# A change to a kernel

A Trainium2 kernel in raw Bass. Each change is traced through the code before it is run; then its result is given, and at the end why.

## The inputs

From the reference program:

~~~python
D_MODEL = 1024
BATCH = 1
SEQ = 2048
DEPTH = 2
EPS = 1e-6
GLA_HEADS = 4
GLA_DK = 64
GLA_DV = 128
GLA_GATE_RANK = 16
GLA_TAU = 16.0
GLA_CHUNK = 64
GLA_WIDTH = GLA_HEADS * GLA_DV
MLA_HEADS = 4
MLA_Q_RANK = 256
MLA_KV_RANK = 128
MLA_NOPE = 128
MLA_ROPE = 64
MLA_V = 128
MLA_QBLOCK = 128
MLA_WIDTH = MLA_HEADS * MLA_V
ROPE_THETA = 10000.0
SG_GROUPS = 8
SG_WIDTH = 2 * D_MODEL
SG_CHUNK = 128
N_EVEN = (DEPTH + 1) // 2
N_ODD = DEPTH // 2
EVEN_SPLITS = (GLA_HEADS * GLA_DK, GLA_HEADS * GLA_DK, GLA_WIDTH, GLA_GATE_RANK, GLA_GATE_RANK, GLA_WIDTH,
               MLA_Q_RANK, MLA_KV_RANK, MLA_ROPE, MLA_WIDTH)
EVEN_IN = sum(EVEN_SPLITS)
ODD_IN = 3 * SG_WIDTH
kernel_name = "hybrid_gla_mla_gmlp_encoder"
_drawn_inputs = setup_inputs
def setup_inputs(seed: int = 0) -> dict:
    key = jax.random.key(seed)
    ks = jax.random.split(key, 32)
    nrm = lambda k, shape, s: jax.random.normal(k, shape, jnp.float32) * s
    gain = lambda k, shape: 1.0 + nrm(k, shape, 0.02)
    D = D_MODEL
    x = nrm(ks[0], (BATCH, SEQ, D), 1.0)
    c = nrm(ks[1], (BATCH, D), 1.0)
    positions = jnp.arange(SEQ, dtype=jnp.int32)[None, :] + jax.random.randint(ks[2], (BATCH, 1), 0, 1024, jnp.int32)
    return {
        "x": x,
        "c": c,
        "positions": positions,
        "w_mod": nrm(ks[3], (DEPTH, D, 3 * D), 0.5 * D ** -0.5),
        "b_mod": nrm(ks[4], (DEPTH, 3 * D), 0.1),
        "g_pre": gain(ks[5], (DEPTH, D)),
        "g_post": gain(ks[6], (DEPTH, D)),
        "w_in_e": nrm(ks[7], (N_EVEN, D, EVEN_IN), D ** -0.5),
        "gla_w_gate_f": nrm(ks[8], (N_EVEN, GLA_GATE_RANK, GLA_HEADS * GLA_DK), GLA_GATE_RANK ** -0.5),
        "gla_b_gate_f": nrm(ks[9], (N_EVEN, GLA_HEADS * GLA_DK), 0.5),
        "gla_w_gate_b": nrm(ks[10], (N_EVEN, GLA_GATE_RANK, GLA_HEADS * GLA_DK), GLA_GATE_RANK ** -0.5),
        "gla_b_gate_b": nrm(ks[11], (N_EVEN, GLA_HEADS * GLA_DK), 0.5),
        "gla_g_norm": gain(ks[12], (N_EVEN, GLA_DV)),
        "mla_g_q": gain(ks[13], (N_EVEN, MLA_Q_RANK)),
        "mla_w_uq": nrm(ks[14], (N_EVEN, MLA_Q_RANK, MLA_HEADS * (MLA_NOPE + MLA_ROPE)), MLA_Q_RANK ** -0.5),
        "mla_g_kv": gain(ks[15], (N_EVEN, MLA_KV_RANK)),
        "mla_w_ukv": nrm(ks[16], (N_EVEN, MLA_KV_RANK, MLA_HEADS * (MLA_NOPE + MLA_V)), MLA_KV_RANK ** -0.5),
        "w_out_e": nrm(ks[17], (N_EVEN, GLA_WIDTH + MLA_WIDTH, D), (GLA_WIDTH + MLA_WIDTH) ** -0.5),
        "w_in_o": nrm(ks[18], (N_ODD, D, ODD_IN), D ** -0.5),
        "sg_g_norm": gain(ks[19], (N_ODD, SG_WIDTH)),
        "sg_b_norm": nrm(ks[20], (N_ODD, SG_WIDTH), 0.02),
        "sg_w_s": nrm(ks[21], (N_ODD, SG_GROUPS, SG_CHUNK, SG_CHUNK), SG_CHUNK ** -0.5),
        "sg_b_s": 1.0 + nrm(ks[22], (N_ODD, SG_GROUPS, SG_CHUNK), 0.1),
        "w_out_o": nrm(ks[23], (N_ODD, SG_WIDTH, D), SG_WIDTH ** -0.5),
    }
def setup_inputs(seed=0):
    import zlib
    import numpy as np
    out = dict(_drawn_inputs(seed))
    spreads = {}
    factors = {'g_pre': 3.381,
     'g_post': 6.079,
     'gla_g_norm': 8.0,
     'mla_g_q': 8.0,
     'mla_g_kv': 8.0,
     'sg_g_norm': 8.0,
     'sg_b_norm': 8.0,
     'sg_b_s': 2.708}
    for name, (base, spread) in spreads.items():
        noise = np.random.default_rng([zlib.crc32(name.encode()), seed]).standard_normal(out[name].shape)
        drawn = base * np.exp(spread * noise) if base else spread * noise
        out[name] = __import__('jax').numpy.asarray(drawn.astype(out[name].dtype))
    for name, factor in factors.items():
        out[name] = (out[name] * factor).astype(out[name].dtype)
    return out
~~~

## The kernel

This version passes the check below. Parts that the changes do not touch are left out, as marked.

~~~python
from contextlib import ExitStack
import numpy as np
import concourse.bass as bass
from concourse import mybir
F32 = mybir.dt.float32
F32R = mybir.dt.float32r
I32 = mybir.dt.int32
ALU = mybir.AluOpType
ACT = mybir.ActivationFunctionType
AX = mybir.AxisListType.X
ds = bass.ds
P = 128
D = 1024
S = 2048
KD = D // P
NT = S // P
NB = S // 512
EPS = 1e-6
TAU = 16.0
GH, DK, DV, RANK = 4, 64, 128, 16
MH, NOPE, ROPE, MV = 4, 128, 64, 128
# ... lines 22 to 31 left out
T_GA, T_GK, T_GQ, T_GV, T_CQ, T_CKV, T_GZ, T_MZ = 0, 1, 2, 5, 9, 11, 12, 16
O_RKR = 2 * RANK
N_TILES = 20
# ... lines 35 to 39 left out
def emit(nc, a, out):
    def scratch(name, shape):
        return nc.dram_tensor(name, shape, F32, kind="Internal").ap()
    projT = scratch("projT", (N_TILES, P, S))
    cumT = scratch("cumT", (4, P, S))
# ... lines 45 to 47 left out
    gla_vs = scratch("gla_vs", (NT, P, GH * DV + 2 * DV))
    gla_a = scratch("gla_a", (NT, P, GH, P))
    sg_v = scratch("sg_v", (S, SGW))
    sgT = scratch("sgT", (CT, P, S))
    with ExitStack() as ctx:
        def sem(name):
            return ctx.enter_context(nc.semaphore(name))
        def at(name, off, shape, dt=F32):
            return nc.alloc_sbuf_tensor_at(name, shape, dt, offset=off)
        K = 1024
        base = (nc.sbuf_base + 63) // 64 * 64
        ident = at("ident", base, [P, P])
        ones = at("ones", base + 512, [P, P])
# ... lines 61 to 72 left out
        X0 = H0 + 128 * K
# ... lines 74 to 90 left out
        PS = ctx.enter_context(nc.psum_tensor("PS", [P, 8, 512], F32))
# ... lines 92 to 187 left out
        def norm_act(act, m):
# ... lines 189 to 191 left out
            if k % 2 == 0:
# ... lines 193 to 197 left out
                act.activation(hTh[:, k, b], PS[:, h_bank(m), :], ACT.Identity, bias=mod_b[:, l, k:k + 1],
                               scale=mod_a[:, l, k:k + 1]).then_inc(s_hh, 1)
# ... lines 200 to 255 left out
        s_wlo = sem("s_wlo")
        s_pb = sem("s_pb")
        s_pev = sem("s_pev")
# ... lines 259 to 278 left out
        NBLK = 4 * N_TILES
# ... lines 280 to 371 left out
        gtots = at("gtots", X0 + 69 * K + 320, [P, 4, NT])
# ... lines 373 to 379 left out
        s_gm = sem("s_gm")
# ... lines 381 to 386 left out
        NG = 8
# ... lines 388 to 430 left out
        def gates_dve(dve, i):
            bank = 2 + 2 * (i % 2)
# ... lines 433 to 472 left out
        s_lk = [sem("s_lk%d" % s) for s in range(4)]
# ... lines 474 to 478 left out
        s_mm = sem("s_mm")
        s_ma = sem("s_ma")
        s_mb = sem("s_mb")
        s_las = [sem("s_las0"), sem("s_las1")]
        NU = 2 * NT
        def level_fe(sp, t, p):
            s, tok = t % 2 * 2 + p, slice(t * P, (t + 1) * P)
# ... lines 486 to 493 left out
        def level_kq(sp, t, p):
            s, tok = t % 2 * 2 + p, slice(t * P, (t + 1) * P)
# ... lines 496 to 501 left out
        def level_store(sp, y):
            t, p = y // 2, y % 2
            sp.wait_ge(s_ma, 5 * y + 5)
            sp.wait_ge(s_mb, y + 1)
            sp.dma_start(gla_a[t, :, 2 * p:2 * p + 2, :], l_att[:, p, :, :]).then_inc(s_las[p], 16)
# ... lines 507 to 535 left out
        def level_pe(pe, y):
            t, p = y // 2, y % 2
            pe.wait_ge(s_mq, y + 1)
            if t:
                pe.wait_ge(s_mm, y - 1)
                pe.wait_ge(s_mb, y - 1)
            pe.sem_inc(s_mlb, 1)
            for l in range(NLV + 1):
                o = (l - 1) % (NLV + 1) * HB
                for b in range(2):
                    mine = slice(HB * b, HB * b + HB)
                    its = slice(HB * (1 - b), HB * (2 - b)) if l == 0 else mine
                    for h in range(2):
                        r = slice(DK * h, DK * h + DK)
                        kk = xa[r, p, 0, l, mine] if l < NLV else l_kq[r, t % 2 * 2 + p, 0, mine]
                        qq = xa[r, p, 1, l, its] if l < NLV else l_kq[r, t % 2 * 2 + p, 1, its]
                        mm = pe.matmul(PS[mine, 2 + 2 * p + h, o:o + HB], kk, qq, start=True, stop=True)
            mm.then_inc(s_mlv, 1)
        def level_sums(dve, y):
            t, p = y // 2, y % 2
            x = tmp_l[:, :, :]
            dve.wait_ge(s_mlv, y + 1)
            if y:
                dve.wait_ge(s_ma, 5 * y)
            dve.tensor_tensor(x, PS[:, 2 + 2 * p:4 + 2 * p, 0:NLV * HB], gmask[:, :].unsqueeze(1).broadcast_to([P, 2, NLV * HB]),
                              ALU.mult).then_inc(s_mm, 1)
            dve.wait_ge(s_mm, y + 1)
            dve.tensor_tensor(x[:, :, 0:3 * HB], x[:, :, 0:3 * HB], x[:, :, 3 * HB:6 * HB], ALU.add).then_inc(s_ma, 1)
            dve.wait_ge(s_ma, 5 * y + 1)
            dve.tensor_tensor(x[:, :, 0:HB], x[:, :, 0:HB], x[:, :, HB:2 * HB], ALU.add).then_inc(s_ma, 1)
            dve.tensor_tensor(x[:, :, 2 * HB:3 * HB], x[:, :, 2 * HB:3 * HB], x[:, :, 6 * HB:7 * HB], ALU.add).then_inc(s_ma, 1)
            dve.wait_ge(s_ma, 5 * y + 3)
            if t:
                dve.wait_ge(s_las[p], 16 * t)
            for b in range(2):
                mine = slice(HB * b, HB * b + HB)
                dve.tensor_tensor(l_att[mine, p, :, mine], x[mine, :, 0:HB], x[mine, :, 2 * HB:3 * HB], ALU.add).then_inc(s_ma, 1)
        def level_across(act, y):
            t, p = y // 2, y % 2
            act.wait_ge(s_mm, y + 1)
            if t:
                act.wait_ge(s_las[p], 16 * t)
            for b in range(2):
                mine = slice(HB * b, HB * b + HB)
                op = act.activation(l_att[mine, p, :, HB * (1 - b):HB * (2 - b)], PS[mine, 2 + 2 * p:4 + 2 * p, NLV * HB:4 * P],
                                    ACT.Copy)
            op.then_inc(s_mb, 1)
# ... lines 583 to 596 left out
        s_bvs = sem("s_bvs")
        s_bss = [sem("s_bss0"), sem("s_bss1")]
# ... lines 599 to 643 left out
        def back_state(dve, n):
# ... lines 645 to 648 left out
            for p in range(2):
                dve.scalar_tensor_tensor(st[:, 1 - n % 2, p, :], st[:, n % 2, p, :], gtot[:, 2 + p, NT - 1 - n:NT - n],
                                         PS[:, 6, (2 + p) * DV:(3 + p) * DV], ALU.mult, ALU.add).then_inc(s_bs, 1)
# ... lines 652 to 662 left out
        def back_contribution(pe, n):
# ... lines 664 to 667 left out
            for h in range(GH):
                r = slice(DK * (h % 2), DK * (h % 2) + DK)
                mm = pe.matmul(PS[r, 6, (2 + h // 2) * DV:(3 + h // 2) * DV], kfT[:, h * DK:(h + 1) * DK],
                               vv[:, h * DV:(h + 1) * DV], start=True, stop=True)
            mm.then_inc(s_bc, 1)
        Y_BACK = NU - NT
        def proj_sp(sp):
# ... lines 675 to 688 left out
            for y in range(NU):
                j, n = 16 + 2 * y, y - Y_BACK
                if y and y % 2 == 0 and j // 4 + 2 < N_TILES:
# ... lines 692 to 698 stand in the diff
                if y == 0:
                    for tp in ((0, 1), (1, 0)):
# ... lines 701 to 708 left out
                if y >= 3:
                    level_store(sp, y - 3)
                if y + 3 < NU:
# ... lines 712 to 715 left out
        def proj_act(act):
# ... lines 717 to 720 left out
            for y in range(NU):
                j, n = 16 + 2 * y, y - Y_BACK
                proj_evict(act, j)
                level_exp(act, y)
                if n >= 0:
# ... lines 726 to 738 stand in the diff
                gates_dve(dve, i)
            for y in range(NU):
# ... lines 741 to 748 left out
                if y >= 2:
                    level_sums(dve, y - 2)
                if n == -2:
                    back_start(dve)
# ... lines 753 to 763 stand in the diff
                gates_pe(pe, i)
            for y in range(NU):
# ... lines 766 to 769 left out
                proj_block(pe, j + 1)
                if n >= 0 and n + 1 < NT:
# ... lines 772 to 795 stand in the diff
        krh = at("krh", M0 + 95 * K, [P, S], F32R)
        krs = at("krs", M0 + 95 * K, [P, S])
# ... lines 798 to 801 left out
        cq32 = at("cq32", M0 + 127 * K, [P, 2, S])
        cql = at("cql", M0 + 127 * K, [P, 2, S], F32R)
        cqh = at("cqh", M0 + 143 * K, [P, 2, S], F32R)
        wq = at("wq", M0 + 79 * K, [P, 2, D])
# ... lines 806 to 808 left out
        cosb = at("cosb", M0 + 171 * K, [P, 2, 512])
        sinb = at("sinb", M0 + 175 * K, [P, 2, 512])
        turns = at("turns", M0 + 179 * K, [P, 512])
# ... lines 812 to 821 stand in the diff
        s_ang = sem("s_ang")
        s_sin, E_sin = s_gl, 2 * NG
# ... lines 824 to 826 left out
        s_pw = sem("s_pw")
# ... lines 828 to 830 left out
        s_psq = sem("s_psq")
# ... lines 832 to 843 left out
        s_ml = [sem("s_ml%d" % s) for s in range(4)]
        s_msx = sem("s_msx")
        s_mqf = sem("s_mqf")
        s_mkf = sem("s_mkf")
        s_mkt = sem("s_mkt")
        s_mkT = sem("s_mkT")
# ... lines 850 to 856 left out
        s_mor = sem("s_mor")
        s_mog = sem("s_mog")
# ... lines 859 to 865 stand in the diff
        Q_ORD = {n: o for o, n in enumerate(Q_COL)}
        NOPE_USE, ROT_USE, SWAP_USE = (1, 3, 6, 9), (4, 7), (5, 8)
        LAT_USES = {1: ((0,), (1,)), 2: ((2, 3), (4,)), 3: ((5,), (6, 7)), 4: ((8,), (9,))}
        N_ANG = 11
# ... lines 870 to 874 left out
        def lat_load(sp, tb):
            if tb >= 2:
                sp.wait_ge(s_pl[tb % 2], 32)
            sp.dma_start(cq32[:, :, blk(tb)], projT[T_CQ:T_CQ + 2, :, blk(tb)].rearrange("n p c -> p n c")).then_inc(s_pl[tb % 2], 16)
            sp.dma_start(ck32[:, blk(tb)], projT[T_CKV, :, blk(tb)]).then_inc(s_pl[tb % 2], 16)
# ... lines 880 to 891 stand in the diff
                    src = O_RKR + ROPE // 2 * ((half + r) % 2)
                    sp.dma_start(dst[half * 32:half * 32 + 32, :], projT[T_GA, src:src + 32, :]).then_inc(s_krl, 16)
# ... lines 894 to 904 left out
        def lat_sp(sp, t):
            if t in POS_AT:
                pos_load(sp, POS_AT[t])
# ... lines 908 to 914 left out
        def lat_weights_act(act):
            act.wait_ge(s_rot, 48)
            act.wait_ge(s_pw, 16)
            for k in range(2):
                act.activation(wqh[:, k, :], wq[:, k, :], ACT.Identity, bias=zero[:, 0:1], scale=mcol[:, 3 + k:4 + k]).then_inc(s_pwh, 1)
        def lat_weights_dve(dve):
            dve.wait_ge(s_rot, 48)
            for k in range(2):
                dve.wait_ge(s_pwh, k + 1)
                dve.scalar_tensor_tensor(wql[:, k, :], wq[:, k, :], mcol[:, 3 + k:4 + k], wqh[:, k, :].bitcast(F32),
                                         ALU.mult, ALU.subtract).then_inc(s_pwl, 1)
        def lat_act(act, t):
            tb, ph = t // 4, t % 4
            if ph == 0 and 1 <= tb:
                act.wait_ge(s_krd, E_krd + 4 * (tb - 1) + 3)
                act.activation(krh[:, blk(tb - 1)], kr32[:, blk(tb - 1)], ACT.Copy).then_inc(s_ph, 1)
            if t == 0:
                lat_weights_act(act)
            if ph == 0 and tb < NB:
# ... lines 934 to 949 stand in the diff
                act.wait_ge(s_pn, tb + 1)
                act.activation(ckh[:, blk(tb)], ck32[:, blk(tb)], ACT.Copy).then_inc(s_ph, 1)
            if t == 5:
                act.wait_ge(s_pkv, E_pkv + 16)
                act.activation(wkh[:, :, :], wkv[:, :, 0:NOPE], ACT.Copy).then_inc(s_pwh, 1)
        def lat_evict(act, t):
            if 2 <= t:
# ... lines 957 to 961 left out
                act.activation(nst[:, m % 2, :], PS[:, l_bank(n), :], ACT.Copy).then_inc(s_qa, 1)
        def lat_dve(dve, t):
# ... lines 964 to 966 left out
            if ph == 0 and 1 <= tb:
                b = blk(tb - 1)
                dve.wait_ge(s_ph, 3 * tb)
                dve.tensor_tensor(krl[:, b], kr32[:, b], krh[:, b].bitcast(F32), ALU.subtract).then_inc(s_krd, 1)
            if ph == 0 and tb < NB:
                b = blk(tb)
                dve.wait_ge(s_ph, 3 * tb + 1)
                dve.wait_ge(s_psq, 2 * tb + 2)
                dve.tensor_tensor(cql[:, :, b], cq32[:, :, b], cqh[:, :, b].bitcast(F32), ALU.subtract).then_inc(s_plo, 1)
            if ph == 1 and tb < NB:
                r = slice(4 * tb, 4 * tb + 4)
                dve.wait_ge(s_pss, tb + 1)
                dve.tensor_scalar(rq2[:, 0, r], PS[:, l_bank(0), 0:4], 1.0 / QR / SM_SCALE ** 2, EPS / SM_SCALE ** 2, ALU.mult,
                                  ALU.add).then_inc(s_pr, 1)
                dve.tensor_scalar(rq2[:, 1, r], PS[:, l_bank(0), 4:8], 1.0 / KVR, EPS, ALU.mult, ALU.add).then_inc(s_pr, 1)
# ... lines 982 to 985 left out
            if ph == 3 and tb < NB:
# ... lines 987 to 989 left out
                dve.wait_ge(s_sin, E_sin + 3 * tb + 3)
                dve.tensor_tensor(kr32[:, b], kr32[:, b], cosb[:, tb % 2, :], ALU.mult).then_inc(s_krd, 1)
                dve.tensor_tensor(krs[:, b], krs[:, b], sinb[:, tb % 2, :], ALU.mult).then_inc(s_krd, 1)
                dve.wait_ge(s_krd, E_krd + 4 * tb + 2)
                dve.tensor_tensor(kr32[:, b], kr32[:, b], krs[:, b], ALU.add).then_inc(s_krd, 1)
                dve.wait_ge(s_ph, 3 * tb + 2)
                dve.tensor_tensor(ckl[:, b], ck32[:, b], ckh[:, b].bitcast(F32), ALU.subtract).then_inc(s_plo, 1)
# ... lines 997 to 999 left out
            if 1 <= t <= NT:
                tb, ph = lat_phase(t)
                r = ph - 3
                if r >= 0:
# ... lines 1004 to 1007 left out
                    elif tb:
                        dve.wait_ge(s_qd, 6 * tb)
                    dve.tensor_tensor(rsw[:, r, :], PS[:, l_bank(n), :], sinb[:, tb % 2, :], ALU.mult).then_inc(s_qd, 1)
                    dve.wait_ge(s_qd, 6 * tb + 3 * r + 2)
                    dve.tensor_tensor(rst[:, r, :], rst[:, r, :], rsw[:, r, :], ALU.add).then_inc(s_qd, 1)
                if 0 <= r + 1 < 2:
# ... lines 1014 to 1017 left out
                    dve.wait_ge(s_sin, E_sin + 3 * tb + 3)
                    dve.tensor_tensor(rst[:, r, :], PS[:, l_bank(n), :], cosb[:, tb % 2, :], ALU.mult).then_inc(s_qd, 1)
        def lat_angle(pool, tb, k):
            magic = float(np.float32(1.5 * 2 ** 23))
            c1 = 6.28125
# ... lines 1023 to 1055 stand in the diff
                        lat_angle(pool, tb, k)
            if t % 4 == 1 and t // 4 < NB:
# ... lines 1058 to 1061 left out
        def lat_pe(pe, t, part):
# ... lines 1063 to 1065 left out
            for n in LAT_USES[ph][part]:
                bank = PS[:, l_bank(n), :]
                if n == 0 and tb:
                    pe.wait_ge(s_qd, 6 * tb - 1)
                elif n in (1, 3, 5, 8):
                    pe.wait_ge(s_qa, 4 * tb + (1, 3, 5, 8).index(n))
                elif n == 2:
                    pe.wait_ge(s_pr, 2 * tb + 2)
                elif n == 4:
                    pe.wait_ge(s_pn, tb + 1)
                elif n in (6, 7, 9):
                    pe.wait_ge(s_qd, 6 * tb + {6: 1, 7: 2, 9: 4}[n])
                if n == 0:
                    pe.wait_ge(s_psq, 2 * tb + 2)
# ... lines 1080 to 1087 stand in the diff
                    for u in range(4):
                        mm = pe.matmul(bank[:, u * P:(u + 1) * P], rq2[:, 1, 4 * tb + u:4 * tb + u + 1].broadcast_to([P, P]),
                                       ident[:, :], start=True, stop=True)
                    mm.then_inc(s_prb, 1)
                else:
# ... lines 1093 to 1096 left out
                    c = slice(Q_COL[n] * P, (Q_COL[n] + 1) * P)
                    for k in range(2):
                        pe.matmul(bank, wqh[:, k, c], cqh[:, k, blk(tb)], start=(k == 0), stop=False)
                        pe.matmul(bank, wqh[:, k, c], cql[:, k, blk(tb)], start=False, stop=False)
                        mm = pe.matmul(bank, wql[:, k, c], cqh[:, k, blk(tb)], start=False, stop=(k == 1))
                    mm.then_inc(s_qp, 1)
        def o_bank(t):
# ... lines 1104 to 1149 stand in the diff
            load_z(2)
# ... lines 1151 to 1156 stand in the diff
                if t >= 2:
                    store(t - 2)
                    if t + 2 < NT:
# ... lines 1160 to 1182 stand in the diff
                    act.wait_ge(s_mss, t)
                act.activation(osq[:, :], PS[:, o_bank(t), :], ACT.Square).then_inc(s_mos, 1)
            def rstd(t):
                act.wait_ge(s_mrb, t + 1)
# ... lines 1187 to 1209 stand in the diff
                s = t % 4
                dve.wait_ge(s_msx, t * 5 + 5)
                if t >= 2:
# ... lines 1213 to 1221 stand in the diff
                    dve.wait_ge(s_mo, t)
                    dve.wait_ge(s_ms, 2 * t)
                for p in range(2):
                    dve.scalar_tensor_tensor(m_st[:, 1 - t % 2, p, :], m_st[:, t % 2, p, :], gtot[:, p, t:t + 1],
                                             PS[:, 7, p * DV:(p + 1) * DV], ALU.mult, ALU.add).then_inc(s_ms, 1)
            def mean(t):
# ... lines 1228 to 1230 left out
                dve.tensor_scalar(ocol[:, t % 2, :], PS[:, n_bank(t), 0:GH], 1.0 / (DK * DV), EPS, ALU.mult, ALU.add
                                  ).then_inc(s_mrr, 1)
            def normed(t):
                dve.wait_ge(s_mor, t + 1)
                if t >= 2:
                    dve.wait_ge(s_mst[t % 2], 16 * (t // 2))
# ... lines 1237 to 1242 stand in the diff
                if t + 1 < NT:
                    q_states(t + 1)
# ... lines 1245 to 1249 left out
        def main_pool(pool):
            def k_state(t):
# ... lines 1252 to 1265 stand in the diff
                    rstd(t - 1)
                if t + 1 < NT:
                    k_state(t + 1)
                if t >= 2:
# ... lines 1270 to 1279 stand in the diff
                pe.wait_ge(s_mkf, t + 1)
                if t:
                    pe.wait_ge(s_mkT, t)
                for p in range(2):
                    mm = pe.transpose(PS[:, 6, p * P:(p + 1) * P], m_kf[:, t % 2, p, :], ident[:, :])
# ... lines 1285 to 1314 stand in the diff
            def spread(t):
                pe.wait_ge(s_mrr, 2 * t + 2)
                for h in range(GH):
                    mm = pe.matmul(PS[:, n_bank(t), h * P:(h + 1) * P], ocol[:, t % 2, h:h + 1].broadcast_to([P, P]), ident[:, :],
# ... lines 1319 to 1324 stand in the diff
                lat_pe(pe, t, 0)
                if t:
# ... lines 1327 to 1329 left out
                if t + 1 < NT:
                    turn(t + 1)
# ... lines 1332 to 1356 left out
        def piece_pe(pe, h, n, bank):
# ... lines 1358 to 1363 left out
            else:
                for t in range(4):
                    tok, o = slice((4 * n - 16 + t) * P, (4 * n - 15 + t) * P), PS[:, bank, t * P:(t + 1) * P]
# ... lines 1367 to 1436 left out
        def attn_pe(pe):
# ... lines 1438 to 1448 left out
            def turn(N, u, c):
# ... lines 1450 to 1463 left out
            def values(h, I, c):
# ... lines 1465 to 1468 left out
                for k in range(4 * c, 4 * c + 4):
                    o, tok = PS[:, 6, 0:2 * P], slice(k * P, (k + 1) * P)
# ... lines 1471 to 1474 left out
            def step(h, i, fill):
                I = i + h * NP_
                first = isinstance(i, int) and i == 0
                for u in range(2):
                    N = i * 2 + (h * NT + u)
# ... lines 1480 to 1533 left out
        def attn_act(act):
            def exps(N, i, u, b):
# ... lines 1536 to 1538 left out
                act.activation(pb_[:, u, blk(b)], PS[:, b, :], ACT.Exp, bias=nm[:, u:u + 1],
                               scale=rq2[:, 0, ds(i * 2 + u, 1)], accum_out=rs4[:, u, b:b + 1]).then_inc(s_exp, 1)
# ... lines 1541 to 1545 left out
            def step(h, i, fill):
                I = i + h * NP_
                for u in range(2):
                    N = i * 2 + (h * NT + u)
# ... lines 1550 to 1586 left out
        def attn_dve(dve):
# ... lines 1588 to 1616 left out
            def step(h, i, fill):
                I = i + h * NP_
                for u in range(2):
                    N = i * 2 + (h * NT + u)
# ... lines 1621 to 1760 left out
        def out_sp(sp, l, out, between=None, before=None, after=None):
# ... lines 1762 to 1812 left out
        def out_act(act, l, between=None, after=None):
# ... lines 1814 to 1829 left out
            def squares(t, i, u, bank=None):
# ... lines 1831 to 1834 left out
                act.activation(o["y"][:, u, :], PS[:, b:b + 2, :].rearrange("p b f -> p (b f)"), ACT.Square,
                               scale=D ** -0.5, accum_out=ossq[:, u:u + 1]).then_inc(s_osq, 1)
# ... lines 1837 to 1909 left out
        def out_pe(pe, l):
# ... lines 1911 to 1913 left out
            for k in range(OK[l]):
# ... lines 1915 to 1917 left out
                for t in range(O_G):
                    tok = slice(t * P, (t + 1) * P)
# ... lines 1920 to 1930 left out
            def tile(t, u):
# ... lines 1932 to 1937 left out
                for k in range(OK[l]):
                    for half in range(2):
                        o, c = PS[:, 4 * u + half, :], slice(half * 512, half * 512 + 512)
# ... lines 1941 to 1960 left out
        s_vlo = sem("s_vlo")
        s_vk = sem("s_vk")
        s_vp = sem("s_vp")
        s_vev = sem("s_vev")
        s_vbn = sem("s_vbn")
        s_vst, E_vst = s_lk, 8 * NT
        s_vs = sem("s_vs")
        def v_load(sp, n):
            if isinstance(n, int) and n == 0:
                sp.wait_ge(s_mod, 8)
# ... lines 1971 to 1973 left out
        def v_sp(sp):
            def store(n, t):
                sp.wait_ge(s_vev, n * NT + t + 3)
                sp.dma_start(sg_v[t * P:(t + 1) * P, ds(n * 512, 512)], vev[:, t % 4, :]).then_inc(s_vst[t % 4], 16)
# ... lines 1978 to 1998 left out
        def v_act_split(act, n):
            act.wait_ge(s_vr, n * 16 + 16)
            for k in range(KD):
                act.wait_ge(s_vk, n * KD + k + 1)
                act.activation(vsh[:, k, :], vsr[:, k, :], ACT.Copy).then_inc(s_vhi, 1)
        def v_act(act):
            def evac(n, t):
                act.wait_ge(s_vp, n * NT + t + 1)
                act.wait_ge(s_vbn, n * NT + t + 1)
                act.wait_ge(s_vst[t % 4], n * 64 + E_vst + 16 * (t // 4) + 1)
# ... lines 2009 to 2072 left out
        def v_pe(pe):
            def tile(n, t):
                pe.wait_ge(s_vev, n * NT + t + 1)
                tok, o = slice(t * P, (t + 1) * P), PS[:, t % 2, :]
# ... lines 2077 to 2315 left out
def lay_out(x, c, positions, w_mod, b_mod, g_pre, g_post, w_in_e, gla_w_gate_f, gla_b_gate_f,
# ... lines 2317 to 2337 left out
    wq = np.concatenate([(qo + r(NOPE)).ravel(), (qo + rp).ravel(), (qo + np.roll(rp, ROPE // 2)).ravel()])
# ... lines 2339 to 2341 left out
    cst = np.concatenate([np.eye(P, dtype=f)] + [m.astype(f) for m in masks] +
                         [np.tile(inv, 4)[:, None], np.where(r(P) % ROPE < ROPE // 2, -1, 1).astype(f)[:, None],
# ... lines 2344 to 2350 left out
        "wq": c_(tile(mla_w_uq[0], wq).reshape(P, 2, D)), "wkv": c_(mla_w_ukv[0].reshape(P, MH, NOPE + MV)),
# ... lines 2352 to 2370 left out
~~~

## The check

Each version is built for the chip and then run in the instruction-level simulator with its race detector on. The run must end, and the outputs must be finite and agree with the reference within bounds. A version can fail by a data race, a semaphore race, a deadlock, NaN or inf, wrong values, a read of memory that it has not written, or a refusal by the build. The simulator fills memory that was never written with NaN and refuses most reads of bytes that still belong to an earlier tile. The race detector takes semaphore waits and drains, with what follows from them, as order. Queue order serves between TensorE's matmuls and transposes, except in the row-tile case below; on another engine it does not order a compute instruction's write after an earlier compute instruction's read, whatever the distance. It also counts as data races, when nothing orders them, two engines on one PSUM bank and 32-partition quadrant, reads included; two matmuls from different row tiles of one tiling mode into one bank and quadrant; and two Pool instructions in which different Q7 cores both read or both write the same 16 partitions, the cores being counted from each operand's start partition. A wait on an engine's compute instruction covers its earlier compute instructions. Most reads of SBUF or PSUM bytes last written under another tensor's name are refused, padding included.

## Change 1, to the kernel above

~~~diff
--- before.py
+++ after.py
@@ -692,7 +692,19 @@
                     proj_load(sp, j // 4 + 2)
                 if n >= 0:
                     back_store_s(sp, n)
+                if y == NU - 3:
+                    sp.wait_ge(s_wlo, N_TILES)
+                    lat_consts(sp)
+                    pos_load(sp, 0)
+                if y == NU - 1:
+                    sp.wait_ge(s_pb, 8 + NBLK - 2)
+                    for t in range(2):
+                        main_fk(sp, t)
                 proj_store(sp, j)
+                if y == NU - 1:
+                    for t in range(2):
+                        main_att(sp, t)
+                    main_vs(sp, 1)
                 if n == -1:
                     back_load(sp, 0)
                     back_decay(sp, 0)
@@ -726,13 +738,14 @@
                     if n + 1 < NT:
                         back_factors(act, n + 1)
                     back_values(act, n)
+                if y == NU - 1:
+                    for t in range(2):
+                        main_factors(act, t)
                 proj_evict(act, j + 1)
                 if n == -1:
                     back_factors(act, 0)
                 if y >= 2:
                     level_across(act, y - 2)
-            for y in range(NU - 2, NU):
-                level_across(act, y)
         def proj_dve(dve):
             gates_dve_start(dve)
             for i in range(NG):
@@ -753,11 +766,14 @@
                 if n >= -1 and n + 1 < NT:
                     back_weighted(dve, n + 1)
             level_products(dve, NU - 1)
-            for y in range(NU - 2, NU):
-                level_sums(dve, y)
         def proj_pool(pool):
             for g in range(2, N_TILES):
                 proj_split(pool, g)
+            for k in range(N_ANG):
+                lat_angle(pool, 0, k)
+            pool.wait_ge(s_pb, 8 + NBLK - 2)
+            for p in range(2):
+                pool.memset(qf[p][:, :, :, :], 0.0).then_inc(s_gm, 1)
         def proj_pe(pe):
             for i in range(NG):
                 proj_block(pe, 8 + i)
@@ -772,24 +788,23 @@
                     back_contribution(pe, n)
                 if y:
                     level_pe(pe, y - 1)
-            level_pe(pe, NU - 1)
         M0 = H0
-        G2 = M0 + 6 * K
-        m_kq = at("m_kq", G2, [P, 4, 2, 2, P])
-        m_fe = at("m_fe", G2 + 8 * K, [P, 4, 2, 2, P])
-        m_vs = at("m_vs", G2 + 16 * K, [P, 4, GH * DV + 2 * DV])
-        attT = at("attT", G2 + 28 * K, [P, 4, GH, P])
-        m_z = at("m_z", G2 + 36 * K, [P, 4, GH, P])
-        m_x = at("m_x", G2 + 44 * K, [P, 2, 3, 2, P])
-        m_kf = at("m_kf", G2 + 50 * K, [P, 2, 2, P])
-        m_kT = at("m_kT", G2 + 52 * K, [P, 2, 2 * P])
-        m_st = at("m_st", G2 + 54 * K, [P, 2, 2, DV])
-        qf = at("qf", G2 + 56 * K, [P, 2, 2, GH, P])
-        osq = at("osq", G2 + 64 * K, [P, GH * P])
-        orr = at("orr", G2 + 66 * K, [P, GH * P])
-        og = at("og", G2 + 68 * K, [P, 2, GH, P])
+        m_fe = [at("m_fe%d" % s, M0 + 8 * s * K, [P, 2, 2, P]) for s in range(4)]
+        m_kq = [at("m_kq%d" % s, M0 + (8 * s + 2) * K, [P, 2, 2, P]) for s in range(4)]
+        attT = [at("attT%d" % s, M0 + (8 * s + 4) * K, [P, GH, P]) for s in range(4)]
+        m_z = [at("m_z%d" % s, M0 + o * K, [P, GH, P]) for s, o in enumerate((6, 14, 38, 53))]
+        m_vs = [at("m_vs%d" % s, M0 + (32 + 8 * s) * K, [P, GH * DV + 2 * DV]) for s in range(4)]
+        m_x = [at("m_x%d" % p, M0 + (35 + 8 * p) * K, [P, 3, 2, P]) for p in range(2)]
+        osq = at("osq", M0 + 22 * K, [P, GH * P])
+        orr = at("orr", M0 + 46 * K, [P, GH * P])
+        m_kf = at("m_kf", M0 + 51 * K, [P, 2, 2, P])
+        m_st = at("m_st", M0 + 30 * K, [P, 2, 2, DV])
+        m_kT = [at("m_kT%d" % p, M0 + (55 + 8 * p) * K, [P, 2 * P]) for p in range(2)]
+        og = at("og", M0 + 59 * K, [P, 2, GH, P])
+        qf = [at("qf%d" % p, M0 + (64 + 8 * p) * K, [P, 2, GH, P]) for p in range(2)]
         ocol = at("ocol", M0 + 196 * K + 160, [P, 2, GH])
-        sq3 = at("sq3", M0, [P, 3, 512])
+        sqq = at("sqq", M0 + 68 * K, [P, 2, 512])
+        sqk = at("sqk", M0 + 76 * K, [P, 512])
         ckh = at("ckh", M0 + 79 * K, [P, S], F32R)
         ckl = at("ckl", M0 + 87 * K, [P, S], F32R)
         ck32 = at("ck32", M0 + 87 * K, [P, S])
@@ -812,10 +827,14 @@
         mturn = at("mturn", M0 + 181 * K, [P, 512])
         absb = at("absb", M0 + 183 * K, [P, 512])
         posi = at("posi", M0 + 185 * K, [P, 512], I32)
+        pos0 = at("pos0", M0 + 145 * K, [P, 512], I32)
+        ang0 = at("ang0", M0 + 145 * K, [P, 512])
+        turns0 = at("turns0", M0 + 147 * K, [P, 512])
+        mturn0 = at("mturn0", M0 + 149 * K, [P, 512])
         wkv = at("wkv", M0 + 188 * K, [P, MH, NOPE + MV])
         wkh = at("wkh", M0 + 192 * K, [P, MH, NOPE], F32R)
         wkl = at("wkl", M0 + 194 * K, [P, MH, NOPE], F32R)
-        mcol = at("mcol", M0 + 196 * K, [P, 8])
+        mcol = at("mcol", X0 + 69 * K + 576, [P, 8])
         rq2 = at("rq2", M0 + 196 * K + 32, [P, 2, NT])
         s_rot = sem("s_rot")
         s_pos, E_pos = s_gc, 80
@@ -859,7 +878,7 @@
         s_mgz = sem("s_mgz")
         s_mst = [sem("s_mst0"), sem("s_mst1")]
         s_mzl, E_mzl = s_ll, 16 * NT
-        M_LOADS = 4
+        s_mla, E_mla = s_lk, 16 * NT // 2
         def blk(tb):
             return slice(tb * 512, (tb + 1) * 512)
         Q_COL = {1: 0, 3: 1, 4: 4, 5: 6, 6: 2, 7: 5, 8: 7, 9: 3}
@@ -880,12 +899,11 @@
         def pos_load(sp, tb):
             if tb:
                 sp.wait_ge(s_ang, N_ANG * (tb - 1) + 1)
-            sp.dma_start(posi[:, :], a["pos"][:, blk(tb)].broadcast_to([P, 512])).then_inc(s_pos, 16)
+            sp.dma_start((posi if tb else pos0)[:, :], a["pos"][:, blk(tb)].broadcast_to([P, 512])).then_inc(s_pos, 16)
         def lat_consts(sp):
             sp.dma_start(mcol[:, 0:3], a["cst"][:, C_INVF:C_N]).then_inc(s_rot, 16)
             sp.dma_start(mcol[:, 3:5], a["gq"]).then_inc(s_rot, 16)
             sp.dma_start(mcol[:, 5:6], a["gkv"]).then_inc(s_rot, 16)
-            sp.dma_start(wq[:, :, :], a["wq"]).then_inc(s_pw, 16)
         def rope_keys(sp):
             for dst, r in ((kr32, 0), (krs, 1)):
                 for half in range(4):
@@ -934,16 +952,17 @@
                 act.wait_ge(s_pl[tb % 2], 32 * (tb // 2 + 1))
                 if tb:
                     act.wait_ge(s_pss, tb)
-                act.activation(sq3[:, 0:2, :], cq32[:, :, blk(tb)], ACT.Square).then_inc(s_psq, 1)
-                act.activation(sq3[:, 2, :], ck32[:, blk(tb)], ACT.Square).then_inc(s_psq, 1)
+                act.activation(sqq[:, :, :], cq32[:, :, blk(tb)], ACT.Square).then_inc(s_psq, 1)
+                act.activation(sqk[:, :], ck32[:, blk(tb)], ACT.Square).then_inc(s_psq, 1)
                 act.activation(cqh[:, :, blk(tb)], cq32[:, :, blk(tb)], ACT.Copy).then_inc(s_ph, 1)
             if tb < NB and ph == (1 if tb else 2):
                 act.wait_ge(s_ang, N_ANG * (tb + 1))
                 if tb >= 2:
                     act.wait_ge(s_qd, 6 * (tb - 1))
                     act.wait_ge(s_krd, E_krd + 4 * (tb - 1))
-                act.activation(sinb[:, tb % 2, :], cosb[:, tb % 2, :], ACT.Sin, scale=mcol[:, 1:2]).then_inc(s_sin, 1)
-                act.activation(absb[:, :], cosb[:, tb % 2, :], ACT.Abs).then_inc(s_sin, 1)
+                ang = cosb[:, tb % 2, :] if tb else ang0[:, :]
+                act.activation(sinb[:, tb % 2, :], ang, ACT.Sin, scale=mcol[:, 1:2]).then_inc(s_sin, 1)
+                act.activation(absb[:, :], ang, ACT.Abs).then_inc(s_sin, 1)
                 act.wait_ge(s_sin, E_sin + 3 * tb + 2)
                 act.activation(cosb[:, tb % 2, :], absb[:, :], ACT.Sin, bias=mcol[:, 2:3], scale=-1.0).then_inc(s_sin, 1)
             if ph == 3 and tb < NB:
@@ -1023,33 +1042,30 @@
             c2 = float(np.float32(np.round((2 * np.pi - c1) * 2 ** 20) / 2 ** 20))
             c3 = float(np.float32(2 * np.pi - c1 - c2))
             lim = float(np.nextafter(np.float32(np.pi), np.float32(0)))
-            ang = cosb[:, tb % 2, :]
+            ang, turn, mturned = (cosb[:, tb % 2, :], turns, mturn) if tb else (ang0[:, :], turns0, mturn0)
             if k == 0:
                 pool.wait_ge(s_pos, E_pos + 16 * (tb + 1))
                 if tb >= 2:
                     pool.wait_ge(s_qd, 6 * (tb - 1))
                     pool.wait_ge(s_krd, E_krd + 4 * (tb - 2) + 2)
-                pool.tensor_copy(ang, posi[:, :]).then_inc(s_ang, 1)
+                pool.tensor_copy(ang, (posi if tb else pos0)[:, :]).then_inc(s_ang, 1)
                 return
             pool.wait_ge(s_ang, N_ANG * tb + k)
             if k == 1:
                 pool.wait_ge(s_rot, 48)
                 pool.tensor_tensor(ang, ang, mcol[:, 0:1].broadcast_to([P, 512]), ALU.mult).then_inc(s_ang, 1)
             elif k == 2:
-                pool.tensor_scalar(turns[:, :], ang, float(1 / (2 * np.pi)), magic, ALU.mult, ALU.add).then_inc(s_ang, 1)
+                pool.tensor_scalar(turn[:, :], ang, float(1 / (2 * np.pi)), magic, ALU.mult, ALU.add).then_inc(s_ang, 1)
             elif k == 3:
-                pool.tensor_scalar(turns[:, :], turns[:, :], -magic, None, ALU.add).then_inc(s_ang, 1)
+                pool.tensor_scalar(turn[:, :], turn[:, :], -magic, None, ALU.add).then_inc(s_ang, 1)
             elif k == N_ANG - 1:
                 pool.tensor_scalar(ang, ang, lim, -lim, ALU.min, ALU.max).then_inc(s_ang, 1)
             elif k % 2 == 0:
-                pool.tensor_scalar(mturn[:, :], turns[:, :], -(c1, c2, c3)[k // 2 - 2], None, ALU.mult).then_inc(s_ang, 1)
+                pool.tensor_scalar(mturned[:, :], turn[:, :], -(c1, c2, c3)[k // 2 - 2], None, ALU.mult).then_inc(s_ang, 1)
             else:
-                pool.tensor_tensor(ang, ang, mturn[:, :], ALU.add).then_inc(s_ang, 1)
+                pool.tensor_tensor(ang, ang, mturned[:, :], ALU.add).then_inc(s_ang, 1)
         def lat_pool(pool, t):
-            if t < 2:
-                for k in range(6 * t, min(6 * t + 6, N_ANG)):
-                    lat_angle(pool, 0, k)
-            else:
+            if t >= 2:
                 tb, part = (t + 2) // 4, (t + 2) % 4
                 if tb < NB and part < 3:
                     for k in range(4 * part, min(4 * part + 4, N_ANG)):
@@ -1080,8 +1096,8 @@
                     for u in range(4):
                         tok = slice(u * P, (u + 1) * P)
                         for k in range(2):
-                            pe.matmul(bank[:, u:u + 1], sq3[:, k, tok], ones[:, 0:1], start=(k == 0), stop=(k == 1))
-                        mm = pe.matmul(bank[:, 4 + u:5 + u], sq3[:, 2, tok], ones[:, 0:1], start=True, stop=True)
+                            pe.matmul(bank[:, u:u + 1], sqq[:, k, tok], ones[:, 0:1], start=(k == 0), stop=(k == 1))
+                        mm = pe.matmul(bank[:, 4 + u:5 + u], sqk[:, tok], ones[:, 0:1], start=True, stop=True)
                     mm.then_inc(s_pss, 1)
                 elif n == 2:
                     pe.wait_ge(s_pk, tb + 1)
@@ -1104,46 +1120,59 @@
             return t % 2
         def n_bank(t):
             return 2 + t % 2
+        def main_fk(sp, t):
+            s, tok = t % 4, slice(t * P, (t + 1) * P)
+            sp.dma_start(m_fe[s].rearrange("p d h c -> p (d h) c"), cumT[0:4, :, tok].rearrange("n p c -> p n c")
+                         ).then_inc(s_ml[s], 16)
+            sp.dma_start(m_kq[s].rearrange("p h w c -> p (h w) c"), projT[T_GK:T_GK + 4, :, tok].rearrange("n p c -> p n c")
+                         ).then_inc(s_ml[s], 16)
+        def main_att(sp, t):
+            for u in range(2):
+                sp.wait_ge(s_las[u], 16 * (t + 1))
+            sp.dma_start(attT[t % 4][:, :, :], gla_a[t, :, :, :]).then_inc(s_mla[t % 4], 16)
+        def main_vs(sp, t):
+            sp.wait_ge(s_bvs, 16 * (NT - t))
+            sp.wait_ge(s_bss[(NT - 1 - t) % 2], 16 * ((NT - 1 - t) // 2 + 1))
+            sp.dma_start(m_vs[t % 4][:, :], gla_vs[t, :, :]).then_inc(s_mla[t % 4], 16)
+        def main_factors(act, t):
+            s, p = t % 4, t % 2
+            act.wait_ge(s_ml[s], 32 * (t // 4 + 1))
+            if t >= 2:
+                act.wait_ge(s_mqf, 2 * (t - 1))
+                act.wait_ge(s_mkf, t - 1)
+            act.activation(m_x[p][:, 0, :, :], m_fe[s][:, 0], ACT.Exp, scale=1.0 / TAU).then_inc(s_msx, 1)
+            for h in range(2):
+                act.activation(m_x[p][:, 1, h, :], m_fe[s][:, 1, h, :], ACT.Exp, bias=gtots[:, 2 + h, t:t + 1],
+                               scale=-1.0 / TAU).then_inc(s_msx, 1)
+                act.activation(m_x[p][:, 2, h, :], m_fe[s][:, 0, h, :], ACT.Exp, bias=gtots[:, h, t:t + 1],
+                               scale=-1.0 / TAU).then_inc(s_msx, 1)
         def main_sp(sp):
             def load(t):
-                s, tok = t % 4, slice(t * P, (t + 1) * P)
                 if t >= 4:
                     sp.wait_ge(s_mo, t - 3)
                     sp.wait_ge(s_mc, t - 3)
-                sp.dma_start(m_fe[:, s].rearrange("p d h c -> p (d h) c"), cumT[0:4, :, tok].rearrange("n p c -> p n c")
-                             ).then_inc(s_ml[s], 16)
-                sp.dma_start(m_kq[:, s].rearrange("p h w c -> p (h w) c"), projT[T_GK:T_GK + 4, :, tok].rearrange("n p c -> p n c")
-                             ).then_inc(s_ml[s], 16)
-                sp.dma_start(m_vs[:, s, :], gla_vs[t, :, :]).then_inc(s_ml[s], 16)
-                sp.wait_ge(s_las[0], 16 * (t + 1))
-                sp.wait_ge(s_las[1], 16 * (t + 1))
-                sp.dma_start(attT[:, s, :, :], gla_a[t, :, :, :]).then_inc(s_ml[s], 16)
+                main_fk(sp, t)
+                main_vs(sp, t)
+                main_att(sp, t)
             def load_z(t):
                 if t >= 4:
                     sp.wait_ge(s_mgz, t - 3)
-                sp.dma_start(m_z[:, t % 4, :, :], projT[T_GZ:T_GZ + 4, :, t * P:(t + 1) * P].rearrange("h p c -> p h c")
+                sp.dma_start(m_z[t % 4][:, :, :], projT[T_GZ:T_GZ + 4, :, t * P:(t + 1) * P].rearrange("h p c -> p h c")
                              ).then_inc(s_mzl[t % 4], 16)
             def store(t):
                 sp.wait_ge(s_mgz, t + 1)
                 sp.dma_start(mixT[0:GH, :, t * P:(t + 1) * P].rearrange("h p c -> p h c"), og[:, t % 2, :, :]
                              ).then_inc(s_mst[t % 2], 16)
-            sp.wait_ge(s_pb, 8 + NBLK)
-            sp.wait_ge(s_bvs, 16 * NT)
-            for u in range(2):
-                sp.wait_ge(s_bss[u], 8 * NT)
-            load(0)
-            lat_consts(sp)
-            load(1)
+            main_vs(sp, 0)
+            level_store(sp, NU - 3)
+            sp.dma_start(wq[:, :, :], a["wq"]).then_inc(s_pw, 16)
             lat_load(sp, 0)
-            for y in range(NU - 3, NU):
-                level_store(sp, y)
+            level_store(sp, NU - 2)
             for j in (NBLK - 2, NBLK - 1):
                 stored(sp, j)
-            for u in range(2):
-                sp.wait_ge(s_las[u], 16 * NT)
-            pos_load(sp, 0)
             load_z(0)
             load(2)
+            level_store(sp, NU - 1)
             load_z(1)
             rope_keys(sp)
             load(3)
@@ -1151,6 +1180,8 @@
             load_z(3)
             lat_load(sp, 1)
             sp.dma_start(wkv[:, :, :], a["wkv"]).then_inc(s_pkv, 16)
+            for u in range(2):
+                sp.wait_ge(s_las[u], 16 * NT)
             for t in range(NT + 2):
                 if t + 4 < NT:
                     load(t + 4)
@@ -1160,23 +1191,11 @@
                         load_z(t + 2)
                 lat_sp(sp, t)
         def main_act(act):
-            def factors(t):
-                s, p = t % 4, t % 2
-                act.wait_ge(s_ml[s], 16 * M_LOADS * (t // 4 + 1))
-                if t >= 2:
-                    act.wait_ge(s_mqf, 2 * (t - 1))
-                    act.wait_ge(s_mkf, t - 1)
-                act.activation(m_x[:, p, 0, :, :], m_fe[:, s, 0], ACT.Exp, scale=1.0 / TAU).then_inc(s_msx, 1)
-                for h in range(2):
-                    act.activation(m_x[:, p, 1, h, :], m_fe[:, s, 1, h, :], ACT.Exp, bias=gtots[:, 2 + h, t:t + 1],
-                                   scale=-1.0 / TAU).then_inc(s_msx, 1)
-                    act.activation(m_x[:, p, 2, h, :], m_fe[:, s, 0, h, :], ACT.Exp, bias=gtots[:, h, t:t + 1],
-                                   scale=-1.0 / TAU).then_inc(s_msx, 1)
             def turned(t):
                 act.wait_ge(s_mkt, t + 1)
                 if t >= 2:
                     act.wait_ge(s_mc, t - 1)
-                act.activation(m_kT[:, t % 2, :], PS[:, 6, 0:2 * P], ACT.Copy).then_inc(s_mkT, 1)
+                act.activation(m_kT[t % 2][:, :], PS[:, 6, 0:2 * P], ACT.Copy).then_inc(s_mkT, 1)
             def squares(t):
                 act.wait_ge(s_mo, t + 1)
                 if t:
@@ -1187,23 +1206,23 @@
                 if t:
                     act.wait_ge(s_mog, t)
                 act.activation(orr[:, :], PS[:, n_bank(t), :], ACT.Copy).then_inc(s_mor, 1)
-            factors(0)
             for t in range(NT + 2):
                 if t < NT:
                     turned(t)
+                if t == 0:
+                    for y in range(NU - 2, NU):
+                        level_across(act, y)
                 lat_evict(act, t)
                 if t >= 2:
                     rstd(t - 2)
                 if 1 <= t <= NT:
                     squares(t - 1)
-                if t + 1 < NT:
-                    factors(t + 1)
+                if t and t + 1 < NT:
+                    main_factors(act, t + 1)
                 lat_act(act, t)
         def main_dve(dve):
             dve.wait_ge(s_pb, 8 + NBLK)
             dve.memset(m_st[:, 0, :, :], 0.0).then_inc(s_gm, 1)
-            dve.memset(m_st[:, 1, :, :], 0.0).then_inc(s_gm, 1)
-            dve.memset(qf[:, :, :, :, :], 0.0).then_inc(s_gm, 1)
             dve.tensor_scalar(ggn[:, :], ggn[:, :], float(DK) ** -0.5, None, ALU.mult).then_inc(s_gm, 1)
             dve.wait_ge(s_gm, 8)
             def q_states(t):
@@ -1213,9 +1232,9 @@
                     dve.wait_ge(s_mo, t - 1)
                 for e in range(2):
                     r = slice(DK * e, DK * e + DK)
-                    dve.tensor_tensor(qf[r, t % 2, :, e:GH:2, :],
-                                      m_kq[r, s, :, 1].unsqueeze(1).broadcast_to([DK, 2, 2, P]),
-                                      m_x[r, t % 2, 0:2], ALU.mult).then_inc(s_mqf, 1)
+                    dve.tensor_tensor(qf[t % 2][r, :, e:GH:2, :],
+                                      m_kq[s][r, :, 1].unsqueeze(1).broadcast_to([DK, 2, 2, P]),
+                                      m_x[t % 2][r, 0:2], ALU.mult).then_inc(s_mqf, 1)
             def state(t):
                 dve.wait_ge(s_mc, t + 1)
                 if t:
@@ -1237,6 +1256,8 @@
                 dve.scalar_tensor_tensor(og[:, t % 2, :, :].rearrange("p h c -> p (h c)"), PS[:, o_bank(t), :], ggn[:, 0:1],
                                          orr[:, :], ALU.mult, ALU.mult).then_inc(s_mog, 1)
             q_states(0)
+            for y in range(NU - 2, NU):
+                level_sums(dve, y)
             for t in range(NT + 2):
                 if t >= 2:
                     normed(t - 2)
@@ -1252,14 +1273,14 @@
                 pool.wait_ge(s_msx, t * 5 + 5)
                 if t >= 2:
                     pool.wait_ge(s_mkt, t - 1)
-                pool.tensor_tensor(m_kf[:, t % 2, :, :], m_kq[:, t % 4, :, 0], m_x[:, t % 2, 2, :, :], ALU.mult).then_inc(s_mkf, 1)
+                pool.tensor_tensor(m_kf[:, t % 2, :, :], m_kq[t % 4][:, :, 0], m_x[t % 2][:, 2, :, :], ALU.mult).then_inc(s_mkf, 1)
             def rstd(t):
                 pool.wait_ge(s_mrr, 2 * t + 1)
                 pool.tensor_tensor(ocol[:, t % 2, :], ocol[:, t % 2, :], negh[:, 0:GH], ALU.pow).then_inc(s_mrr, 1)
             def gated(t):
                 pool.wait_ge(s_mog, t + 1)
                 pool.wait_ge(s_mzl[t % 4], E_mzl + 16 * (t // 4 + 1))
-                pool.tensor_tensor(og[:, t % 2, :, :], og[:, t % 2, :, :], m_z[:, t % 4, :, :], ALU.mult).then_inc(s_mgz, 1)
+                pool.tensor_tensor(og[:, t % 2, :, :], og[:, t % 2, :, :], m_z[t % 4][:, :, :], ALU.mult).then_inc(s_mgz, 1)
             k_state(0)
             for t in range(NT + 2):
                 if 1 <= t <= NT:
@@ -1270,10 +1291,6 @@
                     gated(t - 2)
                 lat_pool(pool, t)
         def main_pe(pe):
-            pe.wait_ge(s_gm, 8)
-            pe.wait_ge(s_mm, NU - 1)
-            pe.wait_ge(s_mb, NU - 1)
-            pe.wait_ge(s_pev, NBLK)
             pe.wait_ge(s_bkT, NT)
             pe.wait_ge(s_bv, NT)
             def turn(t):
@@ -1285,30 +1302,37 @@
                 mm.then_inc(s_mkt, 1)
             def contribution(t):
                 pe.wait_ge(s_mkT, t + 1)
+                pe.wait_ge(s_mla[t % 4], E_mla + 32 * (t // 4 + 1))
                 if t:
                     pe.wait_ge(s_ms, 2 * t)
                 for h in range(GH):
                     r = slice(DK * (h % 2), DK * (h % 2) + DK)
-                    mm = pe.matmul(PS[r, 7, h // 2 * DV:(h // 2 + 1) * DV], m_kT[:, t % 2, h * DK:(h + 1) * DK],
-                                   m_vs[:, t % 4, h * DV:(h + 1) * DV], start=True, stop=True)
+                    mm = pe.matmul(PS[r, 7, h // 2 * DV:(h // 2 + 1) * DV], m_kT[t % 2][:, h * DK:(h + 1) * DK],
+                                   m_vs[t % 4][:, h * DV:(h + 1) * DV], start=True, stop=True)
                 mm.then_inc(s_mc, 1)
             def outputs(t):
                 s = t % 4
                 pe.wait_ge(s_mqf, 2 * t + 2)
                 if t:
                     pe.wait_ge(s_ms, 2 * t)
+                else:
+                    pe.wait_ge(s_gm, 8)
+                    pe.wait_ge(s_pev, NBLK)
                 if t >= 2:
                     pe.wait_ge(s_mog, t - 1)
                 for h in range(GH):
                     o = PS[:, o_bank(t), h * P:(h + 1) * P]
-                    pe.matmul(o, m_vs[:, s, h * DV:(h + 1) * DV], attT[:, s, h, :], start=True, stop=False)
-                    pe.matmul(o, m_st[:, t % 2, h // 2, :], qf[:, t % 2, 0, h, :], start=False, stop=False)
-                    mm = pe.matmul(o, m_vs[:, s, (GH + h // 2) * DV:(GH + 1 + h // 2) * DV], qf[:, t % 2, 1, h, :], start=False, stop=True)
+                    pe.matmul(o, m_vs[s][:, h * DV:(h + 1) * DV], attT[s][:, h, :], start=True, stop=False)
+                    pe.matmul(o, m_st[:, t % 2, h // 2, :], qf[t % 2][:, 0, h, :], start=False, stop=False)
+                    mm = pe.matmul(o, m_vs[s][:, (GH + h // 2) * DV:(GH + 1 + h // 2) * DV], qf[t % 2][:, 1, h, :], start=False, stop=True)
                 mm.then_inc(s_mo, 1)
             def sums(t):
                 pe.wait_ge(s_mos, t + 1)
                 if t >= 2:
                     pe.wait_ge(s_mor, t - 1)
+                elif t == 0:
+                    pe.wait_ge(s_mm, NU)
+                    pe.wait_ge(s_mb, NU)
                 for h in range(GH):
                     mm = pe.matmul(PS[:, n_bank(t), h:h + 1], osq[:, h * P:(h + 1) * P], ones[:, 0:1], start=True, stop=True)
                 mm.then_inc(s_mss, 1)
@@ -1319,6 +1343,7 @@
                                    start=True, stop=True)
                 mm.then_inc(s_mrb, 1)
             turn(0)
+            level_pe(pe, NU - 1)
             for t in range(NT + 1):
                 if t < NT:
                     contribution(t)
~~~

### Trace

1. Hunks in order.
- proj_sp: at y=29 it adds a wait on s_wlo, lat_consts and pos_load(0). At y=31 it adds main_fk(0,1), main_att(0,1) and main_vs(1).
- proj_act: main_factors(0,1) at y=31; the last two level_across calls leave.
- proj_dve and proj_pe: the last level_sums calls and level_pe(31) leave.
- proj_pool: 11 angle steps on ang0, and two qf memsets on s_gm.
- Layout: m_fe, m_kq, attT, m_z, m_vs, m_x, m_kT and qf are split and interleaved over M0..M0+78K; pos0/ang0, turns0 and mturn0 are new at M0+145K..151K; mcol moves.
- `s_mla, E_mla = s_lk, 16 * NT // 2` is new; M_LOADS goes.
- pos_load, squares, lat_angle and lat_pe follow the new names; the wq load leaves lat_consts for main_sp.
- main_sp, main_act, main_dve, main_pool and main_pe: reordered waits; the level tail runs here; start waits move into outputs(0) and sums(0).

2. When are the new M0 bytes free? X0 = H0 + 128K. Eight rows of 2048 fp32 fill 64K, so hTh row k plausibly starts at 8k K, with token blocks 0 to 3 of 2K each. At y=31, j=78 and 79 remain, which are tile 19, blocks 2 and 3. `sp.wait_ge(s_pb, 8 + NBLK - 2)` then frees the first 4K of each row. m_fe0 is 0..2K, m_kq0 2..4K, m_vs1 40..43K, qf0 64..68K and qf1 72..76K: all lie in first halves.

3. m_x0 covers 35..38K, so 36..38K lies in block 2, read by block 78. main_factors(0) follows `proj_evict(act, j)` for j=78, which has to wait for that block's matmuls. m_kf (51..53K) is written by pool after s_msx reaches 5, hence after the same evict. attT0 at 4..6K comes after `proj_store(sp, j)` for 78. The bodies of evict and store are left out, but each must await its block. Bytes of block 3 (m_z0 6..8K, osq 22..24K, m_st 30..32K, m_kT0 55..56K) are written in the main phase after evict(79), stored(79) or s_pb of 88.

4. Is the wq load, 79..87K over hTl, early? It follows `level_store(sp, NU - 3)`, which waits s_mb ≥ 30. That is level_across(29), issued on ACT at y=31 after `proj_evict(act, j + 1)` for 79. A wait on an engine's compute instruction covers its earlier compute instructions, so block 79 is complete.

5. The early angles. pos0 is loaded after s_wlo reaches 20, and pool's first copy waits E_pos+16, which orders its other writes after that. What lay at X0+17K..23K is left out. ang0 overlaps cqh block 1 of k=0 (145..147K), written at t=4. Its readers, the Sin and Abs at t=2, are covered by `act.wait_ge(s_sin, E_sin + 3 * tb + 2)`. The final s_ang of 11 covers turns0 (147..149K) and mturn0 (149..151K). mcol is read after s_rot reaches 48, and wq after s_pw.

6. s_gm: removed are memsets of m_st[1] and qf, two increments; added are two pool memsets. The total stays 8. Slot 1 of m_st is written by state(0) before outputs(1) reads it, so the lost memset is harmless.

7. Does the moved level tail deadlock or collide? PE turn(0) needs s_mkf 1, from pool, from main_factors(0), from main_fk: no loop back. level_pe(31) follows; level_sums(30) waits s_las[0] ≥ 240, given by store 28 at sp y=31; level_sums(31) waits s_las[1] ≥ 240, given by store 29 at the start of main_sp. level_store(30) and (31) need only these.
PSUM: sums(0) waits s_mm and s_mb of 32 before bank 2. lat_pe's first use waits s_psq ≥ 2, and those squares follow level_across(31) on ACT at t=0, itself after s_mm 32, so earlier level reads are finished whichever bank l_bank names. outputs(0) waits s_pev 80. Whether DVE's last read of bank 6 in back_state is ordered before turn(0), and whether wkv overlaps l_att before the final s_las waits, depends on left-out lines; neither is counted.

8. s_mla in its own phase. Each s_lk slot serves t%2*2+p, so 8 level loads per slot; one DMA each gives 128, agreeing with E_mla = 128. main_att(0) and main_att(1) increment s_lk[0] and s_lk[1] at y=31 only after block 78 is stored. PE had then passed level_pe(28) and (29), whose s_mq waits need the products from those loads. load(2) follows level_store(30) and load(3) follows level_store(31), which covers slots 2 and 3. contribution(t) waits `E_mla + 32 * (t // 4 + 1)`: 160 for t=0 (att and vs), 256 for t=12..15. These counts agree.

9. Who else counts on s_lk? The printed line `s_vst, E_vst = s_lk, 8 * NT` keeps a base of 128, and no hunk alters it. The main phase now adds 4 trips × 32 = 128 per slot, so each s_lk enters the odd layer at 256 instead of 128.
A user is evac: `act.wait_ge(s_vst[t % 4], n * 64 + E_vst + 16 * (t // 4) + 1)`, before refilling vev[:, t%4]. The +1 needs one priming increment, in left-out lines; the passing code would otherwise stick at 129.
For n=0, t=0 the threshold is 129. For n=0, t=4 it is 145, meant to mean that store(0,0) has landed; the semaphore is already at least 256. For t=15 it is 177, passed. For n=1, t=12 it is 241, passed. So for n=0 and n=1 no refill waits for a store.

10. Does another wait order the refill? store(0,0) reads vev[:, 0] by DMA after `sp.wait_ge(s_vev, n * NT + t + 3)`. evac(0,4) otherwise waits s_vp ≥ 5 (matmuls) and s_vbn ≥ 5 (the statistics by its name); neither printed threshold is about the store's completion. PE's tile waits on s_vev, again ACT's progress. The Trainium skill's DMA page gives only the full completion increment as evidence that a DMA is done, and that count is now satisfied by old loads. Could a clear lie between? The passing code's base of 128 is exactly the level loads' total, so the count was carried through, not cleared. Nothing restores the order: ACT writes vev slot 0 while the store may still read it.

11. Class and order. The level and main semaphores counted in step 8 hold, so the earlier phases show no certain failure. The stale base is met in the odd layer, at evac(0,4) against store(0,0): an SBUF write after an unordered DMA read. The overtaken wait might instead be reported on the semaphore, or stored values might come out wrong, but the overlapping vev access is what the race detector sees first. The forecast is a data race on vev, caused by E_vst staying at 128 while s_mla advances the same semaphores by 128.

Verdict before the run: it fails with a data race (chance of passing: 7 in 100).

### Result

The version failed with a data race.

~~~text
RaceCondition: Single-core race (core 0)
WRITE(vev_210) without proper synchronization with prior op READ(vev_210) that updates s_lk0 to 273, but this WRITE only waited on s_lk0 >= 257. The prior op is SDMA packets on HWDGE queue of SP (qSPDynamicHW) engines 0,1,2,3,4,5,6,7,8,9,10,11,12,13,14,15 (#782 on engine 0).
Prior Instruction I-1843 :  SP DMACopy wait:S[s_vev]>=3 out=[dt.float32@sg_v_set:[[2048, 128], [1, 512]]] in=[dt.float32@vev_210_set:[[2048, 128], [1, 512]]] queue=qSPDynamicHW mode=Copy oob_is_err=True cce_op=AluOpType.bypass single_packet=False ant_dge_precooked=True  update:S[s_lk0]+=16
Current Instruction I-5173 : ACT Activation wait:S[s_lk0]>=145 out=[dt.float32@vev_210_set:[[2048, 128], [1, 512]]] in=[dt.float32@PS_set:[[4096, 128], [1, 512]], 0, 1, 0] func=ActivationFunctionType.Gelu  update:S[s_vev]++1
~~~

## Trying a fix

Step 9 of the trace found this fault. The read of vev_210 takes s_lk0 from 257 to 273, so the semaphore entered the odd layer's stores 128 higher, while the write waits for 145, which is E_vst 128 + 16 + 1. The base has to become 16 * NT, 256, for all four slots.

~~~diff
--- before.py
+++ after.py
@@ -1989,5 +1989,5 @@
         s_vev = sem("s_vev")
         s_vbn = sem("s_vbn")
-        s_vst, E_vst = s_lk, 8 * NT
+        s_vst, E_vst = s_lk, 16 * NT
         s_vs = sem("s_vs")
         def v_load(sp, n):
~~~

Each s_lk slot now holds 128 from the level loads and 4 * 32 = 128 from the main loads, so evac(0, 4) waits for 256 + 17 = 273, the count the message gives the store. Any wait on s_vst that uses E_vst follows the new base. The risk is a left-out wait with a literal base, or a second fault behind this one in the odd layer; earlier phases ran through. Chance of passing: 85 in 100.

The patched version passed the check.

The run confirms that a base of 256 orders the refills of `vev` as the check requires; the patched version was not run on a chip. The patch cures the fault and gives up nothing of the change. The forecast's 128 from the level loads rests on left-out bodies. A left-out wait with a literal base remains a guess, and the printed lines show no other place to mend.

## Why change 1 failed

The full completion increment of a DMA shows that its read of an SBUF slot is over, so after a store on SP's queue, as here, the engine's write that refills the slot needs a wait whose count includes that increment, or another wait that implies the read is over. The rule comes from the race message and from the Trainium skill's page on DMA. Before the change the base of 128 protected these lines, because nothing but the level loads, and the priming 1 that the wait's +1 counts, had advanced `s_lk`.

A chip can be harmed: with the old count met early, ScalarE could overwrite `vev` while the store still reads it (not run).

The trace in hindsight. The forecast before the first run was right. Steps 9 and 10 decided it: the first found the base, the second named the pair, store(0,0) against evac(0,4).

Step 2's hTh layout was a guess ("plausibly"). Steps 3, 9 and 10 leaned on left-out bodies: evict and store, the priming increment, and the absence of a clear. The counts in the message settle the last two. The doubts of step 7, bank 6 before turn(0) and wkv against l_att, stand unchanged in the patched version, so the check does not object there; that settles nothing about the chip.

To carry over. When a change makes a phase increment a semaphore that a later phase reuses with a fixed starting count, add the new increments to that starting count and recompute the later phase's first refill threshold against the value actually reached.
